# A change to a kernel

A Trainium2 kernel in Tile. Each change is traced through the code before it is run; then its result is given, and at the end why.

## The inputs

From the reference program:

~~~python
D_MODEL = 1024
BATCH = 1
SEQ = 2048
DEPTH = 2
DEC_BATCH = 8
DEC_SEQ = 1
PAST_LEN = 16384
PAGE_SIZE = 128
H_RET = 4
H_M = 4
HEAD_DIM = 128
W_RET = H_RET * HEAD_DIM
W_M = H_M * HEAD_DIM
D_MIX = W_RET + W_M
CONV_W = 4
CHUNK = 128
ROPE_BASE = 10000.0
LN_EPS = 1e-5
GN_EPS = 1e-5
ALPHA = (2 * DEPTH) ** 0.25
BETA = (8 * DEPTH) ** -0.25
N_IN = 4 * W_RET + 5 * W_M + 2 * H_M
SPLITS = [W_RET, 2 * W_RET, 3 * W_RET, 4 * W_RET,
          4 * W_RET + 2 * W_M, 4 * W_RET + 3 * W_M, 4 * W_RET + 4 * W_M,
          4 * W_RET + 5 * W_M, 4 * W_RET + 5 * W_M + H_M]
kernel_name = 'hymba_retention_mlstm_deepnorm_step'
F32 = jnp.float32
_drawn_inputs = setup_inputs
def setup_inputs(seed: int = 0) -> dict:
    key = jax.random.key(seed)
    ks = jax.random.split(key, 20)
    nrm = jax.random.normal
    return {
        'x_prompt': nrm(ks[0], (BATCH, SEQ, D_MODEL), F32),
        'x_sample': nrm(ks[1], (DEC_BATCH, DEC_SEQ, D_MODEL), F32),
        'state_ret': 0.5 * nrm(ks[2], (DEPTH, DEC_BATCH, H_RET, HEAD_DIM, HEAD_DIM), F32),
        'state_mlstm_C': 0.5 * nrm(ks[3], (DEPTH, DEC_BATCH, H_M, HEAD_DIM, HEAD_DIM), F32),
        'state_mlstm_n': 0.5 * nrm(ks[4], (DEPTH, DEC_BATCH, H_M, HEAD_DIM), F32),
        'state_mlstm_m': nrm(ks[5], (DEPTH, DEC_BATCH, H_M), F32),
        'state_conv': nrm(ks[6], (DEPTH, DEC_BATCH, CONV_W - 1, 2 * W_M), F32),
        'w_in': nrm(ks[7], (DEPTH, D_MODEL, N_IN), F32) * D_MODEL ** -0.5,
        'conv_w': nrm(ks[8], (DEPTH, CONV_W, 2 * W_M), F32) * CONV_W ** -0.5,
        'conv_b': 0.02 * nrm(ks[9], (DEPTH, 2 * W_M), F32),
        'b_i': 0.1 * nrm(ks[10], (DEPTH, H_M), F32),
        'b_f': jnp.linspace(3.0, 6.0, H_M, dtype=F32)[None, :] + 0.1 * nrm(ks[11], (DEPTH, H_M), F32),
        'g_ret': 1.0 + 0.02 * nrm(ks[12], (DEPTH, W_RET), F32),
        'g_m': 1.0 + 0.02 * nrm(ks[13], (DEPTH, W_M), F32),
        'w_out': nrm(ks[14], (DEPTH, D_MIX, D_MODEL), F32) * (D_MIX ** -0.5) * BETA,
        'ln_g': 1.0 + 0.02 * nrm(ks[15], (DEPTH, D_MODEL), F32),
        'ln_b': 0.02 * nrm(ks[16], (DEPTH, D_MODEL), F32),
    }
def setup_inputs(seed=0):
    import zlib
    import numpy as np
    out = dict(_drawn_inputs(seed))
    spreads = {}
    factors = {'g_ret': 27.816, 'g_m': 28.979}
    for name, (base, spread) in spreads.items():
        noise = np.random.default_rng([zlib.crc32(name.encode()), seed]).standard_normal(out[name].shape)
        drawn = base * np.exp(spread * noise) if base else spread * noise
        out[name] = __import__('jax').numpy.asarray(drawn.astype(out[name].dtype))
    for name, factor in factors.items():
        out[name] = (out[name] * factor).astype(out[name].dtype)
    return out
~~~

## The kernel

This version passes the check below. Parts that the changes do not touch are left out, as marked.

~~~python
from collections import deque
import numpy as np
import concourse.bass as bass
import concourse.tile as tile
from concourse import mybir
F32 = mybir.dt.float32
F32R = mybir.dt.float32r
AF = mybir.ActivationFunctionType
ALU = mybir.AluOpType
PSUM = bass.MemoryType.PSUM
DRAM = bass.MemoryType.DRAM
P = 128
D = 1024
NK = 8
SEQ = 2048
TB = 512
NCB = TB // P
NTB = SEQ // TB
H = 4
HD = 128
NS = 8
DEPTH = 2
ALPHA = float((2 * DEPTH) ** 0.25)
EPS = 1e-5
ORDER = ["R1", "V0", "Q0", "R2", "Q1", "V1", "Q2", "R0", "V2", "Q3", "R3", "V3"]
PAST_LEN = 16384
ISQ = float(HD ** -0.5)
GAM = [1.0 - 2.0 ** (-5.0 - h) for h in range(H)]
NSLOT = 10
NSTAGE = 9
SAMPLE_HEADS = {(0, 0): (0, 3), (1, 0): (1, 2), (1, 1): (0, 3), (2, 1): (1, 2)}
BLOCK = -1.0
SEM = 0.1
LOSLACK = 2.0
LEAD = 4
CUT = 832
LAT = {
    "VV": 0.05, "VA": 0.04, "VP": 0.06, "VG": 0.08, "VD": 0.1, "AV": 0.04, "AA": 0.05, "AP": 0.06, "AG": 0.08, "AD": 0.1,
    "GV": 0.04, "GA": 0.04, "GG": 0.08, "GP": 0.06, "GD": 0.1, "PV": 0.22, "PA": 0.22, "PG": 0.25, "PP": 0.0, "PD": 0.2,
    "DV": 0.05, "DA": 0.05, "DG": 0.08, "DP": 0.06, "DD": 0.05,
}
OVERLAP = dict(V=0.08, A=0.1, G=0.0)
MARGIN = 0.05
LEAST = dict(acc=2, pa=1, pb=1, pc=2)
MOST = dict(acc=3, pa=2, pb=2, pc=4)
class Sched:
    def __init__(self):
        self.t = 0.0
        self.free = dict(V=0.0, A=0.0, G=0.0, D=0.0)
        self.held = dict(V=deque(maxlen=12), G=deque(maxlen=12))
        self.wr = {}
        self.rd = {}
        self.al = {}
        self.keyed = set()
        self.rings = {}
        self.q = []
        self.bg = []
    def key(self, ap):
        name = ap.tensor.name
        return (name, ap.offset) if name in self.keyed else name
    def note_alloc(self, tag, bufs, ap):
        ring = self.rings.setdefault(tag, deque(maxlen=bufs))
        if len(ring) == bufs:
            self.al[ap.tensor.name] = self.idle(ring[0])
        ring.append(ap.tensor.name)
    def idle(self, name):
        return max(self.wr.get(name, (0.0,))[0], self.rd.get(name, 0.0), self.al.get(name, 0.0))
    def seen(self, key, eng):
        t, e = self.wr.get(key, (0.0, eng))
        return t + LAT[e + eng]
    def start(self, eng, out, ins, ready):
        t = ready
        for a in ins:
            t = max(t, self.seen(self.key(a), eng))
        k = self.key(out)
        return max(t, self.seen(k, eng), self.rd.get(k, 0.0), self.al.get(k, 0.0))
    def done(self, eng, out, ins, end):
        self.wr[self.key(out)] = (end, eng)
        for a in ins:
            k = self.key(a)
            self.rd[k] = max(self.rd.get(k, 0.0), end + SEM)
    def port(self, eng, s):
        for a, e in self.held["G" if eng == "V" else "V"]:
            if a <= s < e:
                s = e
        return s
    def op(self, eng, out, ins, dur, lock):
        s = self.start(eng, out, ins, self.free[eng])
        if lock:
            s = self.port(eng, s)
            self.held[eng].append((s, s + dur))
        self.free[eng] = s + dur - OVERLAP[eng]
        self.done(eng, out, ins, s + dur)
    def finish(self, eng, out, ins, dur, lock=False):
        s = self.start(eng, out, ins, self.free[eng])
        return (self.port(eng, s) if lock else s) + dur
    def at(self, *aps):
        t = 0.0
        for a in aps:
            t = max(t, self.seen(self.key(a), "P"))
        return t + MARGIN
    def add(self, gen):
        try:
            d = next(gen)
        except StopIteration:
            return
        self.q.append([d, gen])
    def pump(self):
        for f in self.bg:
# ... lines 110 to 122 left out
    def wait(self, cond):
        n = 0
        while not cond():
            self.t += 0.1
            self.pump()
            n += 1
            assert n < 5000, "schedule does not proceed"
def cols(ap):
    n = 1
    for s in ap.shape[1:]:
        n *= s
    return n
def cost(eng, name, out, ins, power=False):
    n = cols(ins[0]) if name in ("bn_stats", "reduce_sum") else cols(out)
    wide = sum(1 for a in ins if a.space != PSUM and (cols(a) > 1 or cols(out) == 1))
    local = all(a.space != PSUM for a in ins)
    ptr = sum(1 for a in ins[1:] if cols(a) == 1 and n > 1)
    if eng == "V":
        if name == "bn_aggr":
            return 0.18, False
        if name == "tensor_tensor_scan":
            return 0.2 + n / 480.0, False
        if name == "reciprocal":
            return 0.155 + n / 120.0, False
        copy = name == "tensor_copy" and local
        dur = 0.15 + 0.06 * min(ptr, 1) + n / (1920.0 if copy else 960.0)
        return dur, local and (wide > 1 or copy) and n > 1
    if eng == "A":
        base = 0.16 if name == "copy" and not local else 0.19 if name == "copy" else 0.205
        return base + (0.18 if ptr > 1 else 0.09 if ptr else 0.0) + n / 1200.0, False
    if name == "memset":
        return 0.13 + n / 400.0, False
    if name == "tensor_copy":
        return 0.18 + n / 400.0, True
    return (0.55 if power else 0.18 + n / 460.0), True
class Eng:
    def __init__(self, S, eng, kind):
        self.S, self.eng, self.kind = S, eng, kind
    def __getattr__(self, name):
        fn = getattr(self.eng, name)
        def call(*args, **kw):
            aps = [a for a in list(args) + list(kw.values()) if hasattr(a, "tensor")]
            out, ins = aps[0], aps[1:]
            power = self.kind == "G" and "pow" in str(kw.get("op", args[-1]))
            self.S.op(self.kind, out, ins, *cost(self.kind, name, out, ins, power))
            return fn(*args, **kw)
        return call
def build(tc, I, O):
    nc = tc.nc
    S = Sched()
    V, A, G = Eng(S, nc.vector, "V"), Eng(S, nc.scalar, "A"), Eng(S, nc.gpsimd, "G")
    pools = []
    def pool(name, space=None):
        cm = tc.tile_pool(name=name, bufs=1, space=space) if space is not None else tc.tile_pool(name=name, bufs=1)
        pools.append(cm)
        return cm.__enter__()
    sb = pool("sb")
    ps = pool("ps", PSUM)
    dr = pool("dr", DRAM)
    def st(shape, tag, bufs=1, dt=F32):
        t = sb.tile(shape, dt, tag=tag, name=tag, bufs=bufs)
        S.note_alloc(tag, bufs, t)
        return t
    def bank():
        free = [i for i in range(8) if i not in held]
        return min((S.idle(S.rings["bank%d" % i][0]) if "bank%d" % i in S.rings else 0.0, i) for i in free)
    def pt(tag):
        _, i = bank()
        t = ps.tile([P, 512], F32, tag="bank%d" % i, name=tag, bufs=1)
        S.note_alloc("bank%d" % i, 1, t)
        held[i] = t
        use[tag].append(t)
        return t
    use = dict(acc=[], pa=[], pb=[], pc=[], sT=[], kT=[], kk=[], srow=[])
    held = {}
    def full(tag):
        if len(use[tag]) >= MOST[tag]:
            return True
        others = sum(max(0, LEAST[o] - len(use[o])) for o in LEAST if o != tag)
        return 8 - len(held) <= others or bank()[0] > S.t
    def drop(tag, t):
        use[tag].remove(t)
        for i in [i for i in held if held[i] is t]:
            del held[i]
    def ldma(out, in_):
        size = 1
        for d in out.shape:
            size *= d
        s = max(S.free["D"], S.t) + 4.0 * size / 320e3
        S.free["D"] = s
        S.done("D", out, [in_], s + 2.0)
        nc.sync.dma_start(out=out, in_=in_)
    def tt(out, a, b, op, slack=0.0):
        v = S.finish("V", out, [a, b], *cost("V", "tensor_tensor", out, [a, b]))
        g = S.finish("G", out, [a, b], *cost("G", "tensor_tensor", out, [a, b]))
        (V if v + slack <= g else G).tensor_tensor(out, a, b, op)
    def cp(out, a):
        v = S.finish("V", out, [a], *cost("V", "tensor_copy", out, [a]))
        c = S.finish("A", out, [a], *cost("A", "copy", out, [a]))
        if c <= v + 0.2:
            A.copy(out, a)
        else:
            V.tensor_copy(out, a)
    def pe(out, lhsT, rhs, dur):
        ins = [a for a in (lhsT, rhs) if a.tensor.name not in S.keyed]
        k = S.key(out)
        t = max(S.t, S.rd.get(k, 0.0), S.al.get(k, 0.0))
        for a in ins:
            t = max(t, S.seen(S.key(a), "P"))
        S.t = t + dur
        S.done("P", out, ins, S.t)
    def mmr(out, lhsT, rhs, start, stop, beside=False):
        nc.tensor.matmul(out, lhsT=lhsT, rhs=rhs, start=start, stop=stop)
        pe(out, lhsT, rhs, 0.02 if beside else max(cols(rhs) / 2230.0, 0.11 * lhsT.shape[-1] / 128.0))
    def mmf(out, lhsT, rhs, start=True, stop=True, beside=False):
        nc.tensor.matmul(out, lhsT=lhsT, rhs=rhs, start=start, stop=stop)
        dur = max(cols(rhs) / 580.0, 0.26 * lhsT.shape[-1] / 128.0 if cols(rhs) < 16 else 0.22)
        pe(out, lhsT, rhs, 0.02 if beside else dur)
    def tr(out, in_, ident):
        nc.tensor.transpose(out, in_, ident)
        pe(out, in_, ident, 0.11)
# ... lines 244 to 247 left out
    mdec = [consts[:, (3 + h) * P:(4 + h) * P] for h in range(H)]
    vsc = [consts[:, 7 * P + h:7 * P + h + 1] for h in range(H)]
    epr = [consts[:, 7 * P + 4 + h:7 * P + 5 + h] for h in range(H)]
    ones = st([P, 1], "ones")
    mhalf = st([P, 1], "mhalf")
    epsc = st([P, 1], "epsc")
    zr = st([H, P], "zr")
    vones = [st([P, HD + 1], f"m_v{i}") for i in range(6)]
    fly = dict(R=0, M=0, v=0, tok=0, sy=0, lock=0, th=0, op=0)
    bmask = st([72, NS + P], "bmask")
    KR = st([72, P], "KR", dt=F32R)
    VR = st([72, P], "VR", dt=F32R)
# ... lines 260 to 264 left out
    cwt = [st([P, H, 2, 5], f"cw{l}") for l in range(DEPTH)]
    gb = [st([P, 8], f"gb{l}") for l in range(DEPTH)]
    gout = [st([P, NK], f"gout{l}") for l in range(DEPTH)]
    Sret = [[st([P, HD], f"S{l}{h}") for h in range(H)] for l in range(DEPTH)]
    CN = [[st([P, HD + 1], f"C{l}{h}") for h in range(H)] for l in range(DEPTH)]
# ... lines 270 to 272 left out
    x1d = [dr.tile([P, D], F32, tag=f"x1d{c}", name=f"x1d{c}", bufs=1) for c in range(NCB)]
    xs1d = dr.tile([NS, D], F32, tag="xs1d", name="xs1d", bufs=1)
    S.keyed.update((xh.tensor.name, xl.tensor.name))
    jobs = []
    first = {}
    lows = {}
    def grp(key, ap, n, scale=None, ks=range(NK)):
        first.setdefault(key, {})
        if key[1:] not in lows:
            tag = "low%d%s" % key[1:]
            lows[key[1:]] = dr.tile([NK, P, n], F32, tag=tag, name=tag, bufs=1)
        for k in ks:
            first[key][k] = len(jobs)
            jobs.append(("w", ap, k, n, scale, key))
    def xjob(b, c, halves=(0, 1)):
        for s in halves:
            first["x", b, c] = len(jobs)
            jobs.append(("x", I["xT"][b * NCB + c], s, 512, None, (b, c)))
# ... lines 291 to 323 left out
    L = dict(dma=0, split=0, inuse=0, need=0, staged=0)
    late = deque()
# ... lines 326 to 330 left out
    def samples_use(key):
        heads = SAMPLE_HEADS.get(key[0:2], ())
        if key[2][0] == "O":
            return len(heads) > 0 and 0 not in heads
        return int(key[2][1]) in heads
    def can_stage(n):
        ring = S.rings.get("stage", ())
        for i in range(n):
            q = L["staged"] + i
            if q >= NSTAGE and (q - NSTAGE not in done_with or S.idle(ring[i]) > S.t):
                return False
        return True
    def stage(src):
        t = st([P, 512], "stage", NSTAGE)
        ldma(out=t[:, 0:src.shape[-1]], in_=src)
        L["staged"] += 1
        return t, L["staged"] - 1
# ... lines 348 to 351 left out
        kind, ap, k, n, _, key = jobs[j]
# ... lines 353 to 373 left out
        def low():
            tt(lo, t, hi.bitcast(F32), ALU.subtract)
            done_with.add(q)
            phases[b, 0][("x", "xb")[k], c] = S.at(hi, lo)
        late.append((S.at(hi) - 0.1, low))
    def split_w(j):
        _, ap, k, n, sc, key = jobs[j]
# ... lines 381 to 399 left out
            def low():
                cp(lo, tl[:, 0:n])
                done_with.add(ql)
                wslot[j] = (hi, lo)
            late.append((S.at(tl), low))
            return
        def low():
            if sc is None:
                tt(lo, t[:, 0:n], hi.bitcast(F32), ALU.subtract, 0.0 if urgent else LOSLACK)
            else:
                V.scalar_tensor_tensor(lo, t[:, 0:n], g, hi.bitcast(F32), ALU.mult, ALU.subtract)
            if j not in raw:
                done_with.add(q)
            wslot[j] = (hi, lo)
            keep.append((S.at(lo), lows[key[1:]][k], lo.bitcast(F32)))
        late.append((S.at(hi) - 0.1, low))
    def loader():
        load()
        if keep and keep[0][0] <= S.t:
            _, dst, src = keep.popleft()
            ldma(out=dst, in_=src)
        if late and late[0][0] <= S.t:
            late.popleft()[1]()
        j = L["split"]
        if j >= L["dma"] or len(late) > 3 or S.t < S.at(stg[j][0][0]) or not (S.free["A"] <= S.t + 0.5 or j < L["need"] + 5):
            return
        (split_x if jobs[j][0] == "x" else split_w)(j)
    S.bg.append(loader)
    def until(t):
        while S.t < t:
            S.t = min(t, S.t + 0.1)
            S.pump()
    def slot(key, k):
        j = L["need"] = first[key][k]
        S.wait(lambda: j in wslot)
        return wslot[j]
    def free_slot(key, k):
        j = first[key][k]
        del wslot[j]
        freed.add(j)
        L["inuse"] -= 1
    def mmw(out, lhsT, rhs, w, start, stop):
        until(S.at(w))
        mmr(out, lhsT, rhs, start, stop)
        S.pump()
    def acc_tile():
        S.wait(lambda: not full("acc"))
        return pt("acc")
    def accum(key, out, c, n, last, c0=0):
        sl = slice(c * P, (c + 1) * P)
        ph = phases[key[0:2]]
# ... lines 451 to 462 left out
    def accum_w(key, out, c0, last):
        for k in range(NK):
            hi, lo = slot(key, k)
            mmw(out, hi[:, c0:c0 + P], xh[:, k, :], hi, k == 0, False)
            mmw(out, hi[:, c0:c0 + P], xl[:, k, :], hi, False, False)
            mmw(out, lo[:, c0:c0 + P], xh[:, k, :], lo, False, k == NK - 1)
            if last:
                free_slot(key, k)
            yield k
    def accum_q(key, out, t0, n):
        ph = phases[key[0:2]]
        if key[1:] == (0, ORDER[0]):
            for c in range(t0 // P, (t0 + n) // P):
                S.wait(lambda: ("xb", c) in ph)
                until(ph["xb", c])
        for k in range(NK):
            hi, lo = slot(key, k)
            mmw(out, hi[:, 384:512], xh[:, k, t0:t0 + n], hi, k == 0, False)
            mmw(out, hi[:, 384:512], xl[:, k, t0:t0 + n], hi, False, False)
            mmw(out, lo[:, 384:512], xh[:, k, t0:t0 + n], lo, False, k == NK - 1)
            yield k
# ... lines 484 to 498 left out
    def alone(part):
        make, end = part
        a = make()
        for _ in a[1]:
            pass
        end(a[0])
    def s_rows(key, n):
        b, l, g = key
        h = int(g[1])
        sp = samples[l]
        js = [first[key][k] for k in range(NK)]
        src, flag = (ysT, "yst") if g[0] == "O" else (xsT, "xs")
        yield S.t
        for r in range(2):
            group = js[4 * r:4 * r + 4]
            while (any(j not in raw or S.at(raw[j][0]) > S.t for j in group)
                   or r == 0 and (L["split"] <= js[2] or full("pc") or len(use["srow"]) >= 2 or flag not in sp)):
                yield BLOCK
            if r == 0:
                pc = pt("pc")
                rows = st([NS, 512], "srow", 2)
                use["srow"].append(rows)
            for i, j in enumerate(group):
                t, q = raw.pop(j)
                mmf(pc[32 * i:32 * i + NS, 0:n], src[:, 4 * r + i, :], t[:, 0:n], r == 0, r == 1, i > 0)
                if j in wslot or j in freed or key[0] > 0 and j < L["split"]:
                    done_with.add(q)
        yield S.t
        A.copy(rows[:, 0:n], pc[96:96 + NS, 0:n])
        yield S.at(rows)
        for i in (2, 1, 0):
            V.tensor_tensor(rows[:, 0:n], pc[32 * i:32 * i + NS, 0:n], rows[:, 0:n], ALU.add)
        drop("pc", pc)
        S.add(dict(R=s_ret, Q=s_conv, V=s_ml, O=s_out)[g[0]](sp, h, rows))
    def q_unit(ph, h, acc, t0, n):
        rq = ph["rq"].get(h)
        if rq is None:
            rq = ph["rq"][h] = st([P, TB], "r_q", 2)
        sl = slice(t0, t0 + n)
        cos, sin = ph["ropeT"][:, 0, sl], ph["ropeT"][:, 1, sl]
        while fly["th"]:
            yield BLOCK
        fly["th"] = 1
        t = st([P, TB], "c_th", 1)[:, 0:n]
        V.tensor_tensor(rq[:, sl], acc[:, 0:n], cos, ALU.mult)
        V.tensor_tensor(t[0:64], acc[64:128, 0:n], sin[64:128], ALU.mult)
        V.tensor_tensor(t[64:128], acc[0:64, 0:n], sin[0:64], ALU.mult)
        drop("acc", acc)
        yield S.at(t) - 0.3
        tt(rq[:, sl], rq[:, sl], t, ALU.add)
        fly["th"] = 0
        for c in range(t0 // P, (t0 + n) // P):
            ph["rq"][h, c] = rq[:, c * P:(c + 1) * P]
    def ret_unit(ph, h, c, acc):
        b, l = ph["b"], ph["l"]
        cos = ph["rope"][:, 0, c, :]
        sin = ph["rope"][:, 1, c, :]
        fly["R"] += 1
        e = st([P, 384], "r_e", 2)
        cp(e, acc[:, 0:384])
        drop("acc", acc)
        yield S.at(e)
        rot = st([P, P], "r_rot", 4)
        t2 = st([P, P], "r_t2", 2)
        V.scalar_tensor_tensor(t2[:, 0:64], e[:, 64:128], -1.0, sin, ALU.mult, ALU.mult)
        tt(t2[:, 64:128], e[:, 0:64], sin, ALU.mult)
        tt(rot.rearrange("p (a d) -> p a d", a=2), e[:, 0:P].rearrange("p (a d) -> p a d", a=2),
           cos.unsqueeze(1).to_broadcast([P, 2, 64]), ALU.mult)
        gate = st([P, HD], "r_g", 4)
        A.activation(gate, e[:, 256:384], AF.Tanh, scale=0.5)
        vv = st([P, HD], "r_v", 4)
        A.mul(vv, e[:, 128:256], vsc[h])
        yield min(S.at(rot, t2), S.t + 0.6)
        tt(rot, rot, t2, ALU.add)
        V.scalar_tensor_tensor(gate, gate, 1.0, e[:, 256:384], ALU.add, ALU.mult)
        yield S.at(rot)
        while full("pa") or len(use["kT"]) >= 2:
            yield BLOCK
        pa = pt("pa")
        tr(pa[:, 0:P], rot, ident)
        kT = st([P, P], "r_kT", 2)
        use["kT"].append(kT)
        cp(kT, pa[:, 0:P])
        yield S.at(kT)
        while len(use["sT"]) >= 3 or (h, c) not in ph["rq"] or S.at(ph["rq"][h, c]) > S.t:
            yield BLOCK
        qT = ph["rq"][h, c]
        mmf(pa[:, 256:384], kT, qT)
        drop("kT", kT)
        sT = st([P, P], "sT", 3)
        use["sT"].append(sT)
        V.tensor_tensor(sT, pa[:, 256:384], mdec[h], ALU.mult)
        drop("pa", pa)
        yield S.at(sT, vv)
        start = b == 0 and c == 0
        Sx = Sret[l][h]
        while full("pb") or ph["rs"][h] != c or (not start and S.at(Sx) > S.t):
            yield BLOCK
        pb = pt("pb")
        mmf(pb[:, 256:384], rot, vv)
        mmf(pb[:, 0:P], sT, vv, True, start)
        if not start:
            mmf(pb[:, 0:P], qT, Sx, False, True)
        drop("sT", sT)
        stt = st([P, 6], "bst", 3)
        mv = st([P, 2], "bmv", 3)
        fac = st([P, 1], "fac", 3)
        V.bn_stats(stt, pb[:, 0:P])
        V.bn_aggr(mv, stt)
        if start:
            V.tensor_copy(Sx, pb[:, 256:384])
        else:
            V.scalar_tensor_tensor(Sx, Sx, float(GAM[h] ** P), pb[:, 256:384], ALU.mult, ALU.add)
        ph["rs"][h] = c + 1
        if (b, c) == (NTB - 1, NCB - 1):
            ldma(out=O["ret_p"][l, h], in_=Sx)
        yield S.at(mv)
        G.tensor_tensor(fac, mv[:, 1:2], epr[h], ALU.add)
        G.tensor_tensor(fac, fac, mhalf, ALU.pow)
        yield S.at(fac)
        A.mul(gate, gate, fac)
        yield S.at(gate)
        V.scalar_tensor_tensor(ph["y"][c][:, h * HD:(h + 1) * HD], pb[:, 0:P], mv[:, 0:1], gate,
                               ALU.subtract, ALU.mult)
        drop("pb", pb)
        ph["yr"][c] += 1
        fly["R"] -= 1
    def conv_unit(ph, h, which, acc):
        b, l = ph["b"], ph["l"]
        U = st([P, TB + 3], "c_U", 2)
        hl = halo[l][:, h, which, :]
        cp(U[:, 3:TB + 3], acc)
        drop("acc", acc)
        if b == 0:
            G.memset(U[:, 0:3], 0.0)
# ... lines 634 to 642 left out
        a = st([P, TB], "c_q" if which == 0 else "c_k", 1)
        A.activation(a, U[:, 3:TB + 3], AF.Identity, bias=cw[:, 4:5], scale=cw[:, 3:4])
        for j in range(3):
            yield S.at(a) - 0.3
            V.scalar_tensor_tensor(a, U[:, j:j + TB], cw[:, j:j + 1], a, ALU.mult, ALU.add)
        yield S.at(a)
        while fly["th"]:
            yield BLOCK
        fly["th"] = 1
        th = st([P, TB], "c_th", 1)
        A.activation(th, a, AF.Tanh, scale=0.5)
        yield S.at(th) - 0.2
        V.scalar_tensor_tensor(a, th, 1.0, a, ALU.add, ALU.mult)
        fly["th"] = 0
        ph["qk"][h, which] = a
        if which == 0:
            return
        yield S.t + 0.2
        while h not in ph["rows"] or S.at(*ph["rows"][h]) > S.t:
            yield BLOCK
        qt, arg = ph["rows"][h]
        wc = st([P, NCB], "c_wc", 2)
        V.tensor_copy(wc, qt.rearrange("p (c t) -> p c t", t=P)[:, :, P - 1])
        tt(qt, qt, ph["qk"][h, 0], ALU.mult)
        yield S.t + 0.2
        arg3 = arg.rearrange("p (c t) -> p c t", t=P)
        tt(arg3, neg.unsqueeze(1).to_broadcast([P, NCB, P]), arg3, ALU.subtract)
        yield S.at(arg, a)
        ph["mh"][h] = (ph["qk"][h, 0], a, qt, wc, arg)
    def rows_unit(ph, h):
        while not ph["gates"] or h > 0 and ph["ms"][h - 1] < NCB:
            yield BLOCK
        qt = st([P, TB], "c_qt", 1)
        arg = st([P, TB], "c_arg", 1)
        for t, src in ((qt, ph["wid"]), (arg, ph["Md"])):
            ldma(out=t, in_=src[h:h + 1, :].to_broadcast([P, TB]))
        ph["rows"][h] = (qt, arg)
    def log_sigmoid(out, f, shape, tag):
        def tmp(i):
            return st(shape, f"{tag}{i}", 1)
        ab, e, r, s2, q = tmp(0), tmp(1), tmp(2), tmp(3), tmp(4)
        V.scalar_tensor_tensor(ab, f, -1.0, f, ALU.mult, ALU.max)
        A.activation(e, ab, AF.Exp, scale=-1.0)
# ... lines 686 to 695 left out
    def gates_unit(ph):
# ... lines 697 to 703 left out
        pc = pt("pc")
# ... lines 705 to 714 left out
        V.tensor_copy(bL, pc[0:H, 32:32 + NCB])
        drop("pc", pc)
        ph["u"] = u
        yield S.at(u)
        while full("pc"):
            yield BLOCK
        pc = pt("pc")
# ... lines 722 to 727 left out
        for c in range(NCB):
            sl = slice(c * P, (c + 1) * P)
            V.tensor_tensor_scan(Mr[:, sl], zr, pc[0:H, sl], mp[:, c:c + 1], ALU.add, ALU.max)
            dst = mp[:, c + 1:c + 2] if c + 1 < NCB else mcar[l]
            V.tensor_tensor(dst, Mr[:, (c + 1) * P - 1:(c + 1) * P], bL[:, c:c + 1], ALU.add)
        drop("pc", pc)
        yield S.at(Mr, mp)
        ph["Md"] = dr.tile([H, TB], F32, tag="Md", name="Md", bufs=2)
# ... lines 736 to 738 left out
        pc = pt("pc")
# ... lines 740 to 742 left out
        for c in range(NCB):
            sl = slice(c * P, (c + 1) * P)
            A.activation(wi[:, sl], Mr[:, sl], AF.Exp, bias=mp[:, c:c + 1], scale=-1.0)
        emt = st([P, NCB, H], "g_emt", 2)
        V.tensor_tensor(emt, pc[:, 0:nn].rearrange("p (c h) -> p c h", h=H), bcol, ALU.add)
        drop("pc", pc)
        yield S.at(wi, emt)
        A.activation(emt, emt, AF.Exp, scale=-1.0)
        ph["wid"] = dr.tile([H, TB], F32, tag="wid", name="wid", bufs=2)
        ldma(out=ph["wid"], in_=wi)
        ph["emt"] = emt
        yield S.at(ph["wid"], ph["Md"], emt)
        ph["gates"] = True
        if b == NTB - 1:
            ldma(out=O["m_p"][l], in_=mcar[l])
    def m_unit(ph, h, c, acc):
        b, l = ph["b"], ph["l"]
        w0 = 264 if h == 0 else 256
        fly["M"] += 1
        e = st([P, 264], "m_e", 2)
        v1 = vones[fly["v"] % 6]
        fly["v"] += 1
        A.copy(e[:, 0:w0], acc[:, 0:w0])
        A.copy(v1[:, 0:HD], acc[:, w0:w0 + HD])
        drop("acc", acc)
        yield S.at(e)
        gt = st([P, 256], "m_t", 2)
        A.activation(gt, e[:, 0:256], AF.Tanh, scale=0.5)
        if h == 0:
            V.tensor_tensor(ph["G"][:, c, :], e[:, 256:264], gb[l], ALU.add)
            if c == NCB - 1:
                S.add(gates_unit(ph))
        yield S.at(gt)
        gate = st([P, HD], "m_g", 6)
        V.scalar_tensor_tensor(gate, gt[:, P:2 * P], 1.0, e[:, P:2 * P], ALU.add, ALU.mult)
        V.scalar_tensor_tensor(gate, gt[:, 0:P], 1.0, gate, ALU.add, ALU.mult)
        while h not in ph["mh"] or full("pa") or len(use["sT"]) >= 3 or len(use["kk"]) >= 2:
            yield BLOCK
        qp, kp, qt, wc, arg = ph["mh"][h]
        sl = slice(c * P, (c + 1) * P)
        W = st([P, P], "m_W", 2)
        A.activation(W, arg[:, sl], AF.Exp, bias=ph["u"][:, c, h:h + 1])
        pa = pt("pa")
        tr(pa[:, 0:P], kp[:, sl], ident)
        mmf(pa[:, P:2 * P], kp[:, sl], qp[:, sl])
        sT = st([P, P], "sT", 3)
        use["sT"].append(sT)
        kk = st([P, P], "m_kk", 2)
        use["kk"].append(kk)
        yield S.at(W)
        V.scalar_tensor_tensor(sT, pa[:, P:2 * P], 0.25 * ISQ, W, ALU.mult, ALU.mult)
        V.tensor_scalar(kk, pa[:, 0:P], W[:, P - 1:P], 0.25 * ISQ, ALU.mult, ALU.mult)
        drop("pa", pa)
        yield S.at(sT, kk)
        start = b == 0 and c == 0
        C = CN[l][h]
        while full("pb") or ph["ms"][h] != c or (not start and S.at(C) > S.t):
            yield BLOCK
        pb = pt("pb")
        mmf(pb[:, 256:256 + HD + 1], kk, v1)
        mmf(pb[:, 0:HD + 1], sT, v1, True, start)
        if not start:
            mmf(pb[:, 0:HD + 1], qt[:, sl], C, False, True)
        drop("kk", kk)
        drop("sT", sT)
        stt = st([P, 6], "bst", 3)
        mv = st([P, 2], "bmv", 3)
        fac = st([P, 1], "fac", 3)
        rd = st([P, 1], "rd", 3)
        V.bn_stats(stt, pb[:, 0:HD])
        V.scalar_tensor_tensor(rd, pb[:, HD:HD + 1], -1.0, ph["emt"][:, c, h:h + 1], ALU.mult, ALU.max)
        V.tensor_tensor(rd, rd, pb[:, HD:HD + 1], ALU.max)
        V.bn_aggr(mv, stt)
        V.reciprocal(rd, rd)
        V.tensor_scalar(fac, mv[:, 1:2], rd, rd, ALU.mult, ALU.mult)
        if start:
            V.tensor_copy(C, pb[:, 256:256 + HD + 1])
        else:
            V.scalar_tensor_tensor(C, C, wc[:, c:c + 1], pb[:, 256:256 + HD + 1], ALU.mult, ALU.add)
        ph["ms"][h] = c + 1
        if (b, c) == (NTB - 1, NCB - 1):
            V.tensor_scalar(C, C, 2.0, None, ALU.mult)
            ldma(out=O["CN_p"][l, h], in_=C)
        yield S.at(fac)
        G.tensor_tensor(fac, fac, epsc, ALU.add)
        G.tensor_tensor(fac, fac, mhalf, ALU.pow)
        G.tensor_tensor(fac, fac, rd, ALU.mult)
        yield S.at(fac)
        A.mul(gate, gate, fac)
        yield S.at(gate)
        V.scalar_tensor_tensor(ph["y"][c][:, (H + h) * HD:(H + h + 1) * HD], pb[:, 0:HD], mv[:, 0:1], gate,
                               ALU.subtract, ALU.mult)
        drop("pb", pb)
        ph["ym"][c] += 1
        fly["M"] -= 1
    def to_operand(src, c, flag, scope, ready=None):
        done = []
        while ready is None and fly["op"]:
            yield BLOCK
        fly["op"] += ready is None
        for s in range(2):
            while full("pc") or (ready is not None and not ready(s)) or S.at(src) > S.t:
                yield BLOCK
            pc = pt("pc")
            for k in range(4):
                kk = 4 * s + k
                tr(pc[:, k * P:(k + 1) * P], src[:, kk * P:(kk + 1) * P], ident)
            hi = xh[:, 4 * s:4 * s + 4, c * P:(c + 1) * P]
            lo = xl[:, 4 * s:4 * s + 4, c * P:(c + 1) * P]
            pv = pc.rearrange("p (k t) -> p k t", t=P)
            cp(hi, pv)
            done.append((hi, lo, pv, pc))
            if ready is not None or s == 1:
                yield S.at(hi) - 0.1
                for hi, lo, pv, pc in done:
                    V.tensor_tensor(lo, pv, hi.bitcast(F32), ALU.subtract)
                    drop("pc", pc)
                if s == 0:
                    done = []
            else:
                yield S.t + 0.2
        fly["op"] -= ready is None
        scope[flag] = S.at(*[d[1] for d in done])
    def wait_x(ph, c):
        if ("x", ph["b"], c) in first and ph["l"] == 0:
            L["need"] = first["x", ph["b"], c]
        S.wait(lambda: ("x", c) in ph)
        until(ph["x", c])
    def norm_unit(ph, c, nxt):
        b, l = ph["b"], ph["l"]
        r, bst = ph["r"][c], ph["bst"][c]
        mv = st([P, 2], "l_mv", 2)
        fac = st([P, 2], "l_fac", 2)
        last = (b, l) == (NTB - 1, DEPTH - 1)
        fast = (b, l) == (NTB - 1, DEPTH - 1)
        cut = CUT if last else 832
        lnt = ph["ln"]
        V.bn_aggr(mv, bst if last and c == NCB - 1 else bst[:, 0:2, :])
        if fast:
            V.scalar_tensor_tensor(r[:, 0:cut], r[:, 0:cut], mv[:, 0:1], lnt[:, 0, 0:cut], ALU.subtract, ALU.mult)
        yield S.at(mv) - 0.1
        G.tensor_tensor(fac[:, 0:1], mv[:, 1:2], epsc, ALU.add)
        G.tensor_tensor(fac[:, 0:1], fac[:, 0:1], mhalf, ALU.pow)
        yield S.at(fac) - 0.1
        V.scalar_tensor_tensor(fac[:, 1:2], mv[:, 0:1], -1.0, fac[:, 0:1], ALU.mult, ALU.mult)
        yield S.at(fac) - 0.2
        dst = O["y"][(b * NCB + c) * P:(b * NCB + c + 1) * P, :] if l == DEPTH - 1 else x1d[c]
        if fast:
            A.activation(r[:, cut:D], r[:, cut:D], AF.Identity, bias=fac[:, 1:2], scale=fac[:, 0:1])
            V.scalar_tensor_tensor(r[:, 0:cut], r[:, 0:cut], fac[:, 0:1], lnt[:, 1, 0:cut], ALU.mult, ALU.add)
            G.tensor_tensor(r[:, cut:D], r[:, cut:D], lnt[:, 0, cut:D], ALU.mult)
            if last:
                ldma(out=dst[:, 0:cut], in_=r[:, 0:cut])
            G.tensor_tensor(r[:, cut:D], r[:, cut:D], lnt[:, 1, cut:D], ALU.add)
            if last:
                ldma(out=dst[:, cut:D], in_=r[:, cut:D])
        else:
            for s in range(2):
                q = slice(512 * s, 512 * s + 512)
                A.activation(r[:, q], r[:, q], AF.Identity, bias=fac[:, 1:2], scale=fac[:, 0:1])
            for w, op in ((0, ALU.mult), (1, ALU.add)):
                yield S.at(r) - 0.6
                for s in range(2):
                    q = slice(512 * s, 512 * s + 512)
                    while l == DEPTH - 1 and min(S.free["V"], S.free["G"] + 0.6) > S.t + 0.3:
                        yield BLOCK
                    tt(r[:, q], r[:, q], lnt[:, w, q], op)
        yield S.at(r)
        if not last:
            ldma(out=dst, in_=r)
        if l < DEPTH - 1:
            for d in to_operand(r, c, ("x", c), nxt):
                yield d
        fly["tok"] -= 1
    def s_norm(pb, y, gate, epst, rd=None):
        stt = st([NS, 6], "s_st", 1)
        mv = st([NS, 2], "s_mv", 1)
        fac = st([NS, 1], "s_fac", 1)
        V.bn_stats(stt, pb)
        V.bn_aggr(mv, stt)
        if rd is not None:
            V.tensor_scalar(mv[:, 1:2], mv[:, 1:2], rd, rd, ALU.mult, ALU.mult)
        yield S.at(mv)
        G.tensor_tensor(fac, mv[:, 1:2], epst, ALU.add)
        G.tensor_tensor(fac, fac, mhalf[0:NS, :], ALU.pow)
        if rd is not None:
            G.tensor_tensor(fac, fac, rd, ALU.mult)
        G.tensor_tensor(gate, gate, fac.to_broadcast([NS, HD]), ALU.mult)
        yield S.at(gate)
        V.scalar_tensor_tensor(y, pb, mv[:, 0:1], gate, ALU.subtract, ALU.mult)
    def s_attn(qrow, qT, St, o, scale):
        while full("pc") or S.at(St) > S.t:
            yield BLOCK
        pc = pt("pc")
# ... lines 937 to 948 left out
    def s_pair(krow, vrow):
        A.copy(KR[0:NS, :], krow)
        A.copy(VR[0:NS, :], vrow)
        A.copy(KR[32:32 + NS, :], krow)
        A.copy(VR[64:64 + NS, :], vrow)
        yield S.at(KR, VR) - 0.1
        V.tensor_tensor(KR[64:64 + NS, :], krow, KR[0:NS, :].bitcast(F32), ALU.subtract)
        V.tensor_tensor(VR[32:32 + NS, :], vrow, VR[0:NS, :].bitcast(F32), ALU.subtract)
    def s_outer(half):
        Vm = st([72, 4, HD], "s_Vm", 1, F32R)
        tt(Vm, VR.bitcast(F32).unsqueeze(1).to_broadcast([72, 4, HD]),
           bmask[:, 4 * half:4 * half + 4].unsqueeze(2).to_broadcast([72, 4, HD]), ALU.mult)
        yield S.at(Vm)
        while full("pc"):
            yield BLOCK
        pc = pt("pc")
        mmr(pc, KR, Vm.rearrange("p b e -> p (b e)"), True, True)
        drop("pc", pc)
        yield pc
    def s_lock(ph):
        while fly["lock"]:
            yield BLOCK
        fly["lock"] = 1
        if "ys" not in ph:
            while fly["sy"]:
                yield BLOCK
            ph["ys"] = st([NS, D], "s_y", 1)
# ... lines 976 to 982 left out
        cos = rope_s[:, 0, :]
        sin = rope_s[:, 1, :]
        rot = st([NS, 256], "s_rot", 1)
        t2 = st([NS, 256], "s_t2", 1)
# ... lines 987 to 997 left out
        gate = st([NS, HD], "s_g", 1)
# ... lines 999 to 1005 left out
        V.reduce_sum(dot, prod, axis=mybir.AxisListType.X)
# ... lines 1007 to 1034 left out
        pc = pt("pc")
# ... lines 1036 to 1048 left out
        A.activation(t, a, AF.Tanh, scale=0.5)
# ... lines 1050 to 1056 left out
        pc = pt("pc")
# ... lines 1058 to 1064 left out
    def s_gates(ph, rows):
# ... lines 1066 to 1070 left out
        W = st([NS, 4, H], "s_W", 1)
# ... lines 1072 to 1087 left out
        pc = pt("pc")
# ... lines 1089 to 1096 left out
        w0 = 264 if h == 0 else 256
# ... lines 1098 to 1108 left out
        gt = st([NS, 256], "s_t2", 1)
        A.activation(gt, rows[:, 0:256], AF.Tanh, scale=0.5)
        gate = st([NS, HD], "s_mg", 1)
# ... lines 1112 to 1155 left out
    def s_operand(src, scope, flag):
# ... lines 1157 to 1159 left out
        pc = pt("pc")
# ... lines 1161 to 1165 left out
        else:
            V.tensor_tensor(ysT, pv, gout[scope["l"]].unsqueeze(2).to_broadcast([P, NK, NS]), ALU.mult)
        drop("pc", pc)
        yield S.at(xsT, ysT)
        scope[flag] = True
    def s_out(ph, n2, rows):
        l = ph["l"]
        q = slice(512 * n2, 512 * n2 + 512)
        if n2 == 0:
            ph["rs"] = st([NS, D], "s_y", 1)
            fly["sy"] = 1
            ldma(out=ph["rs"], in_=I["xs"] if l == 0 else xs1d)
        rs = ph["rs"]
        yield S.at(rs, rows)
        V.scalar_tensor_tensor(rs[:, q], rs[:, q], ALPHA, rows, ALU.mult, ALU.add)
        drop("srow", rows)
        if n2 == 1:
            while "ln" not in ph:
                yield BLOCK
            S.add(s_final(ph, rs, samples[l + 1] if l + 1 < DEPTH else None))
    def s_final(ph, r, nxt):
        l = ph["l"]
        bst = st([NS, 2, 6], "s_st2", 1)
        mv = st([NS, 2], "s_mv", 1)
        fac = st([NS, 1], "s_fac", 1)
        for s in range(2):
            V.bn_stats(bst[:, s, :], r[:, 512 * s:512 * s + 512])
        V.bn_aggr(mv, bst)
        G.tensor_tensor(fac, mv[:, 1:2], epsc[0:NS, :], ALU.add)
        G.tensor_tensor(fac, fac, mhalf[0:NS, :], ALU.pow)
        V.tensor_scalar(r, r, mv[:, 0:1], fac, ALU.subtract, ALU.mult)
        V.tensor_tensor(r, r, ph["ln"][0:NS, 0, :], ALU.mult)
        V.tensor_tensor(r, r, ph["ln"][0:NS, 1, :], ALU.add)
        yield S.at(r)
        if l == DEPTH - 1:
            ldma(out=O["ysamp"], in_=r)
            fly["sy"] = 0
            return
        ldma(out=xs1d, in_=r)
        for d in s_operand(r, nxt, "xs"):
            yield d
        fly["sy"] = 0
    phases = {}
    for b in range(NTB):
        for l in range(DEPTH):
            phases[b, l] = dict(b=b, l=l, gates=False, qk={}, rq={}, mh={}, rows={}, rs=[0] * H, ms=[0] * H, yr=[0] * NCB, ym=[0] * NCB, xf=[False] * NCB, o1=[False] * NCB,
                                y={}, r={}, bst={})
    samples = [dict(l=l, sqk={}, sW=None, sd=0) for l in range(DEPTH)]
    ropes = {}
    def phase(b, l):
        ph = phases[b, l]
        nxt = phases.get((b, l + 1) if l + 1 < DEPTH else (b + 1, 0))
        sp = samples[l]
        heads = SAMPLE_HEADS.get((b, l), ())
        last_heads = len(heads) > 0 and 0 not in heads
        ph["rope"], ph["ropeT"] = ropes[b]
        ph["G"] = st([P, NCB, 8], "g_G", 1)
        for c in range(NCB):
            ph["y"][c] = None
        if 0 in heads:
            def sbuf_unit():
                while L["dma"] < 2 * NK:
                    yield BLOCK
                sp["sbuf"] = st([P, H, 2, 3, NS], "s_buf", 1)
                ldma(out=sp["sbuf"], in_=I["sbufT"][l])
                for j in range(2):
                    ldma(out=O["conv_s"][l, :, :, j, :], in_=I["sbuf"][l, :, :, j + 1, :])
            S.add(sbuf_unit())
        if last_heads:
            def ysg():
                while sp["sd"] < 2 * H:
                    yield BLOCK
                for d in s_operand(sp["ys"], sp, "yst"):
                    yield d
            S.add(ysg())
        def yt(c):
            def ready(half):
                return ph["xf"][c] and (ph["yr"] if half == 0 else ph["ym"])[c] == H
            yield S.t
            for d in to_operand(ph["y"][c], c, ("yt", c), ph, ready):
                yield d
            r = st([P, D], "tok", NCB)
            ldma(out=r, in_=I["x"][(b * NCB + c) * P:(b * NCB + c + 1) * P, :] if l == 0 else x1d[c])
            ph["r"][c] = r
            ph["bst"][c] = st([P, 4, 6], "l_bst", NCB)
        for g in ORDER:
# ... lines 1252 to 1259 left out
                def part(w):
                    def make():
                        acc = acc_tile()
                        return acc, accum_w(key, acc, w * P, w == 1)
                    return make, lambda acc: S.add(conv_unit(ph, h, w, acc))
# ... lines 1265 to 1268 left out
            def part(c):
                def make():
                    wait_x(ph, c)
                    acc = acc_tile()
                    return acc, accum(key, acc[:, 0:n], c, n, c == NCB - 1)
                def end(acc):
                    if ph["y"][c] is None:
                        S.wait(lambda: fly["tok"] < NCB)
                        fly["tok"] += 1
                        ph["y"][c] = st([P, D], "tok", NCB)
                    ph["xf"][c] = g == ORDER[-1]
                    if g[0] == "R":
                        S.wait(lambda: fly["R"] < 4)
                        S.add(ret_unit(ph, h, c, acc))
                    else:
                        S.wait(lambda: fly["M"] < 6)
                        S.add(m_unit(ph, h, c, acc))
                return make, end
            def qpart(t0, tn):
                def make():
                    for c in range(t0 // P, (t0 + tn) // P):
                        wait_x(ph, c)
                    acc = acc_tile()
                    return acc, accum_q(key, acc[:, 0:tn], t0, tn)
                return make, lambda acc: S.add(q_unit(ph, h, acc, t0, tn))
# ... lines 1294 to 1397 left out
    def table(pos):
        ang = (pos.astype(np.float32)[:, None] * inv[None, :]).astype(np.float64)
        return np.stack([np.cos(ang), np.sin(ang)]).astype(np.float32)
    rope = table(np.arange(SEQ)).reshape(2, NTB, NCB, P, half).transpose(1, 3, 0, 2, 4)
    cT, sT = table(np.arange(SEQ)).transpose(0, 2, 1)
# ... lines 1403 to 1409 left out
    return dict(consts=consts, rope=rope, ropeT=ropeT, rope_s=rope_s, bmask=bmask)
def layouts(a):
    W = H * HD
# ... lines 1413 to 1417 left out
    def cols(i):
        return w[..., i * W:(i + 1) * W].reshape(DEPTH, P, NK, H, HD)
    def heads(ids):
        return np.concatenate([cols(i) for i in ids], axis=-1).transpose(0, 3, 1, 2, 4)
# ... lines 1422 to 1440 left out
OUTS = dict(
# ... lines 1442 to 1445 left out
def kernel(**inputs):
# ... lines 1447 to 1451 left out
    arrays, I, O = {}, {}, {}
    for name, arr in host.items():
        arr = np.ascontiguousarray(arr)
        arrays[f"in_{name}"] = arr
        I[name] = nc.dram_tensor(f"in_{name}", arr.shape, mybir.dt.from_np(arr.dtype), kind="ExternalInput").ap()
    for name, shape in OUTS.items():
        O[name] = nc.dram_tensor(f"out_{name}", shape, F32, kind="ExternalOutput").ap()
# ... lines 1459 to 1474 left out
~~~

## The check

Each version is built for the chip and then run in the instruction-level simulator with its race detector on. The run must end, and the outputs must be finite and agree with the reference within bounds. A version can fail by a data race, a semaphore race, a deadlock, NaN or inf, wrong values, a read of memory that it has not written, or a refusal by the build. The simulator fills memory that was never written with NaN and refuses most reads of bytes that still belong to an earlier tile. Tile gives a tile its slot at its first write; tiles of one tag take their slots in the order in which the code first writes them, while other ready work may be reordered; a deadlock over slots is found when the kernel is built. The race detector takes semaphore waits and drains, with what follows from them, as order. Queue order serves between TensorE's matmuls and transposes, except in the row-tile case below; on another engine it does not order a compute instruction's write after an earlier compute instruction's read, whatever the distance. It also counts as data races, when nothing orders them, two engines on one PSUM bank and 32-partition quadrant, reads included; two matmuls from different row tiles of one tiling mode into one bank and quadrant; and two Pool instructions in which different Q7 cores both read or both write the same 16 partitions, the cores being counted from each operand's start partition. A wait on an engine's compute instruction covers its earlier compute instructions. Most reads of SBUF or PSUM bytes last written under another tensor's name are refused, padding included.

## Change 1, to the kernel above

~~~diff
--- before.py
+++ after.py
@@ -27,7 +27,7 @@
 ISQ = float(HD ** -0.5)
 GAM = [1.0 - 2.0 ** (-5.0 - h) for h in range(H)]
 NSLOT = 10
-NSTAGE = 9
+NSTAGE = 10
 SAMPLE_HEADS = {(0, 0): (0, 3), (1, 0): (1, 2), (1, 1): (0, 3), (2, 1): (1, 2)}
 BLOCK = -1.0
 SEM = 0.1
@@ -41,13 +41,14 @@
 }
 OVERLAP = dict(V=0.08, A=0.1, G=0.0)
 MARGIN = 0.05
+GLATE = 0.3
 LEAST = dict(acc=2, pa=1, pb=1, pc=2)
 MOST = dict(acc=3, pa=2, pb=2, pc=4)
 class Sched:
     def __init__(self):
         self.t = 0.0
         self.free = dict(V=0.0, A=0.0, G=0.0, D=0.0)
-        self.held = dict(V=deque(maxlen=12), G=deque(maxlen=12))
+        self.book = dict(V=deque(maxlen=16), G=deque(maxlen=16))
         self.wr = {}
         self.rd = {}
         self.al = {}
@@ -80,15 +81,33 @@
             k = self.key(a)
             self.rd[k] = max(self.rd.get(k, 0.0), end + SEM)
     def port(self, eng, s):
-        for a, e in self.held["G" if eng == "V" else "V"]:
-            if a <= s < e:
-                s = e
+        for b in self.book["G" if eng == "V" else "V"]:
+            if b[2] and b[0] <= s < b[1]:
+                s = b[1]
         return s
+    def push(self, eng, s, end):
+        late = [b for b in self.book[eng] if b[2] and s < b[0] < end]
+        if not late:
+            return
+        first = min(b[0] for b in late)
+        d = end - first
+        for b in self.book[eng]:
+            if b[0] >= first:
+                k = b[3]
+                if self.wr.get(k) == (b[1], eng):
+                    self.wr[k] = (b[1] + d, eng)
+                b[0] += d
+                b[1] += d
+                for k in b[4]:
+                    self.rd[k] = max(self.rd.get(k, 0.0), b[1] + SEM)
+        self.free[eng] += d
     def op(self, eng, out, ins, dur, lock):
         s = self.start(eng, out, ins, self.free[eng])
         if lock:
             s = self.port(eng, s)
-            self.held[eng].append((s, s + dur))
+            self.push("G" if eng == "V" else "V", s, s + dur)
+        if eng in self.book:
+            self.book[eng].append([s, s + dur, lock, self.key(out), [self.key(a) for a in ins]])
         self.free[eng] = s + dur - OVERLAP[eng]
         self.done(eng, out, ins, s + dur)
     def finish(self, eng, out, ins, dur, lock=False):
@@ -193,7 +212,7 @@
         held[i] = t
         use[tag].append(t)
         return t
-    use = dict(acc=[], pa=[], pb=[], pc=[], sT=[], kT=[], kk=[], srow=[])
+    use = dict(acc=[], pa=[], pb=[], pc=[], sT=[], kT=[], kk=[], srow=[], t2=[], gt=[])
     held = {}
     def full(tag):
         if len(use[tag]) >= MOST[tag]:
@@ -215,7 +234,7 @@
     def tt(out, a, b, op, slack=0.0):
         v = S.finish("V", out, [a, b], *cost("V", "tensor_tensor", out, [a, b]))
         g = S.finish("G", out, [a, b], *cost("G", "tensor_tensor", out, [a, b]))
-        (V if v + slack <= g else G).tensor_tensor(out, a, b, op)
+        (V if v + slack <= g + GLATE else G).tensor_tensor(out, a, b, op)
     def cp(out, a):
         v = S.finish("V", out, [a], *cost("V", "tensor_copy", out, [a]))
         c = S.finish("A", out, [a], *cost("A", "copy", out, [a]))
@@ -552,25 +571,28 @@
     def ret_unit(ph, h, c, acc):
         b, l = ph["b"], ph["l"]
         cos = ph["rope"][:, 0, c, :]
-        sin = ph["rope"][:, 1, c, :]
         fly["R"] += 1
-        e = st([P, 384], "r_e", 2)
-        cp(e, acc[:, 0:384])
-        drop("acc", acc)
-        yield S.at(e)
+        while "sins" not in ph or len(use["t2"]) >= 2:
+            yield BLOCK
+        sin = ph["sins"][:, :, c, :]
+        gate = st([P, HD], "r_g", 4)
+        vv = st([P, HD], "r_v", 4)
         rot = st([P, P], "r_rot", 4)
         t2 = st([P, P], "r_t2", 2)
-        V.scalar_tensor_tensor(t2[:, 0:64], e[:, 64:128], -1.0, sin, ALU.mult, ALU.mult)
-        tt(t2[:, 64:128], e[:, 0:64], sin, ALU.mult)
-        tt(rot.rearrange("p (a d) -> p a d", a=2), e[:, 0:P].rearrange("p (a d) -> p a d", a=2),
-           cos.unsqueeze(1).to_broadcast([P, 2, 64]), ALU.mult)
-        gate = st([P, HD], "r_g", 4)
-        A.activation(gate, e[:, 256:384], AF.Tanh, scale=0.5)
-        vv = st([P, HD], "r_v", 4)
-        A.mul(vv, e[:, 128:256], vsc[h])
-        yield min(S.at(rot, t2), S.t + 0.6)
+        use["t2"].append(t2)
+        rv = rot.rearrange("p (a d) -> p a d", a=2)
+        tv = t2.rearrange("p (a d) -> p a d", a=2)
+        kv = acc[:, 0:P].rearrange("p (a d) -> p a d", a=2)
+        A.mul(vv, acc[:, 128:256], vsc[h])
+        A.activation(gate, acc[:, 256:384], AF.Tanh, scale=0.5)
+        yield S.at(gate) - 0.2
+        V.scalar_tensor_tensor(gate, gate, 1.0, acc[:, 256:384], ALU.add, ALU.mult)
+        V.tensor_tensor(rv, kv, cos.unsqueeze(1).to_broadcast([P, 2, 64]), ALU.mult)
+        V.tensor_tensor(tv, kv[:, ::-1, :], sin, ALU.mult)
+        drop("acc", acc)
+        yield S.at(rot, t2) - 0.1
         tt(rot, rot, t2, ALU.add)
-        V.scalar_tensor_tensor(gate, gate, 1.0, e[:, 256:384], ALU.add, ALU.mult)
+        drop("t2", t2)
         yield S.at(rot)
         while full("pa") or len(use["kT"]) >= 2:
             yield BLOCK
@@ -613,7 +635,7 @@
         if (b, c) == (NTB - 1, NCB - 1):
             ldma(out=O["ret_p"][l, h], in_=Sx)
         yield S.at(mv)
-        G.tensor_tensor(fac, mv[:, 1:2], epr[h], ALU.add)
+        tt(fac, mv[:, 1:2], epr[h], ALU.add)
         G.tensor_tensor(fac, fac, mhalf, ALU.pow)
         yield S.at(fac)
         A.mul(gate, gate, fac)
@@ -759,23 +781,25 @@
         b, l = ph["b"], ph["l"]
         w0 = 264 if h == 0 else 256
         fly["M"] += 1
-        e = st([P, 264], "m_e", 2)
+        while len(use["gt"]) >= 2:
+            yield BLOCK
         v1 = vones[fly["v"] % 6]
         fly["v"] += 1
-        A.copy(e[:, 0:w0], acc[:, 0:w0])
+        gt = st([P, 256], "m_t", 2)
+        use["gt"].append(gt)
         A.copy(v1[:, 0:HD], acc[:, w0:w0 + HD])
-        drop("acc", acc)
-        yield S.at(e)
-        gt = st([P, 256], "m_t", 2)
-        A.activation(gt, e[:, 0:256], AF.Tanh, scale=0.5)
+        A.activation(gt, acc[:, 0:256], AF.Tanh, scale=0.5)
+        yield S.at(gt) - 0.2
+        gate = st([P, HD], "m_g", 6)
+        V.scalar_tensor_tensor(gate, gt[:, P:2 * P], 1.0, acc[:, P:2 * P], ALU.add, ALU.mult)
         if h == 0:
-            V.tensor_tensor(ph["G"][:, c, :], e[:, 256:264], gb[l], ALU.add)
+            V.tensor_tensor(ph["G"][:, c, :], acc[:, 256:264], gb[l], ALU.add)
             if c == NCB - 1:
                 S.add(gates_unit(ph))
-        yield S.at(gt)
-        gate = st([P, HD], "m_g", 6)
-        V.scalar_tensor_tensor(gate, gt[:, P:2 * P], 1.0, e[:, P:2 * P], ALU.add, ALU.mult)
+        drop("acc", acc)
+        yield S.at(gate) - 0.2
         V.scalar_tensor_tensor(gate, gt[:, 0:P], 1.0, gate, ALU.add, ALU.mult)
+        drop("gt", gt)
         while h not in ph["mh"] or full("pa") or len(use["sT"]) >= 3 or len(use["kk"]) >= 2:
             yield BLOCK
         qp, kp, qt, wc, arg = ph["mh"][h]
@@ -811,10 +835,10 @@
         rd = st([P, 1], "rd", 3)
         V.bn_stats(stt, pb[:, 0:HD])
         V.scalar_tensor_tensor(rd, pb[:, HD:HD + 1], -1.0, ph["emt"][:, c, h:h + 1], ALU.mult, ALU.max)
-        V.tensor_tensor(rd, rd, pb[:, HD:HD + 1], ALU.max)
+        V.scalar_tensor_tensor(rd, rd, 1e18, pb[:, HD:HD + 1], ALU.min, ALU.max)
         V.bn_aggr(mv, stt)
-        V.reciprocal(rd, rd)
-        V.tensor_scalar(fac, mv[:, 1:2], rd, rd, ALU.mult, ALU.mult)
+        V.scalar_tensor_tensor(rd, rd, EPS, rd, ALU.mult, ALU.mult)
+        V.tensor_tensor(fac, mv[:, 1:2], rd, ALU.add)
         if start:
             V.tensor_copy(C, pb[:, 256:256 + HD + 1])
         else:
@@ -824,9 +848,7 @@
             V.tensor_scalar(C, C, 2.0, None, ALU.mult)
             ldma(out=O["CN_p"][l, h], in_=C)
         yield S.at(fac)
-        G.tensor_tensor(fac, fac, epsc, ALU.add)
         G.tensor_tensor(fac, fac, mhalf, ALU.pow)
-        G.tensor_tensor(fac, fac, rd, ALU.mult)
         yield S.at(fac)
         A.mul(gate, gate, fac)
         yield S.at(gate)
@@ -871,8 +893,8 @@
     def norm_unit(ph, c, nxt):
         b, l = ph["b"], ph["l"]
         r, bst = ph["r"][c], ph["bst"][c]
-        mv = st([P, 2], "l_mv", 2)
-        fac = st([P, 2], "l_fac", 2)
+        mv = st([P, 2], "l_mv", NCB)
+        fac = st([P, 2], "l_fac", NCB)
         last = (b, l) == (NTB - 1, DEPTH - 1)
         fast = (b, l) == (NTB - 1, DEPTH - 1)
         cut = CUT if last else 832
@@ -1219,6 +1241,16 @@
         heads = SAMPLE_HEADS.get((b, l), ())
         last_heads = len(heads) > 0 and 0 not in heads
         ph["rope"], ph["ropeT"] = ropes[b]
+        if l == 0:
+            def sins_unit():
+                while S.key(ph["rope"]) not in S.wr or S.at(ph["rope"]) > S.t:
+                    yield BLOCK
+                sins = st([P, 2, NCB, 64], "sins", 1)
+                V.tensor_scalar(sins[:, 0], ph["rope"][:, 1], -1.0, None, ALU.mult)
+                A.copy(sins[:, 1], ph["rope"][:, 1])
+                for d in range(DEPTH):
+                    phases[b, d]["sins"] = sins
+            S.add(sins_unit())
         ph["G"] = st([P, NCB, 8], "g_G", 1)
         for c in range(NCB):
             ph["y"][c] = None
~~~

### Trace

**Step 1. The hunks in order.**
- `NSTAGE` 9→10: tag "stage" ([P,512] F32) gains one slot.
- `GLATE`, `held`→`book`, `port`, `push`, `op`: Python timing model.
- `use` gains `t2` and `gt`; `tt` compares with `g + GLATE`.
- `ret_unit`: tag `r_e` goes; vv, gate, rot and t2 are made straight from the PSUM `acc`; reads `ph["sins"]`; new wait on `use["t2"]`.
- `fac` in `ret_unit`: `G.tensor_tensor` becomes `tt`.
- `m_unit` head: tag `m_e` goes; v1, gt, gate and `G` are read from `acc`; wait on `use["gt"]`.
- `m_unit` tail: the reciprocal is replaced by `EPS*rd*rd`; two Pool ops go.
- `norm_unit`: `l_mv`, `l_fac` 2→4 slots.
- `phase`: new tile "sins" [P,2,4,64], one slot, written by `sins_unit`.

**Step 2. Space.** Added: stage 2048 B, sins 2·4·64·4 = 2048 B, and two extra slots each of two [P,2] tags, 32 B before padding. Removed: `r_e` 2·1536 = 3072 B, `m_e` 2·1056 = 2112 B. The net is about −1 KiB, so SBUF does not grow even with small-tile padding.

**Step 3. Timing model.** Does `push` corrupt anything? Book entries are lists `[s, end, lock, key, keys]`. In `push`, `self.wr.get(k) == (b[1], eng)` is tested before `b[1] += d`, so the latest write moves with its op. For engine A, `if eng in self.book` is false and `cost` returns lock False, so `push` is never called with A. `d = end - first` is positive and finite because `s < b[0] < end`. Predicted times follow, and with them the V/G choice and the order of issue. Each `tt` call seen has SBUF operands only (`rot,t2`, `mv,epr`, `lo,t,hi` among them), so Pool never meets PSUM. All of those start at partition 0, so the Q7 cores line up.

**Step 4. Stage ring.** `can_stage` uses `q - NSTAGE` and `ring[i]`, and `stage` calls `st(..., NSTAGE)`. All three follow the constant. For q = 10 the guard looks at q = 0, which is the ring's oldest. Consistent.

**Step 5. `ret_unit` values.** `kv = acc[:,0:P]` seen as [P,2,64]; `kv[:, ::-1, :]` gives (k2, k1). `sins[:,0]` is −sin and `sins[:,1]` is sin. So t2 = (−k2·sin, k1·sin), equal to the removed pair. rot = k·cos + t2. Gate is tanh(g/2), then (gate+1)·g, read from `acc[:,256:384]`, as before. Shapes: `ph["sins"][:, :, c, :]` is [P,2,64], which matches. Each Vector instruction has a single PSUM tensor input. The negative outer step is an ordinary access-pattern step for the engine, and it stays inside the row. Whether the builder's slicing takes `::-1` cannot be read from the printed lines, so it remains a small build risk.

**Step 6. PSUM sharing.** Can ScalarE and VectorE meet on the acc bank? `A.mul`, `A.activation` and then three V reads are all on one tensor, and Tile serialises two engines on one bank within a tensor. The bank is reused only after `drop("acc", acc)`, which stands after the last read `V.tensor_tensor(tv, ...)`. In `m_unit` the drop follows the gate and the `ph["G"]` reads; the v1 copy of columns 264:392 is issued earlier. So a later tile of "bankN" is written only after all readers are issued.

**Step 7. Slots of t2, rot, gate, vv.** Four units fly at most (`fly["R"] < 4`), with rot, gate and vv at 4 slots each. t2 has 2: the third unit stays at `len(use["t2"]) >= 2` until a `drop("t2", t2)` that follows t2's last read. The holder's progress needs only V, A and time, not an acc bank, so no cycle arises. If two units write rot in swapped order, four slots still cover four live tiles.

**Step 8. gt and m_g.** The holder drops gt before the `while h not in ph["mh"]` wait, so it cannot wait on gates while keeping gt. `m_g` has 6 slots for at most 6 units. Closed.

**Step 9. v1 rotation.** `fly["v"]` is now taken after the gt wait, so could a slot be overwritten while still needed? v1 is last read at `mmf(pb[:, 0:HD+1], sT, v1, ...)`, gated by `ph["ms"][h] != c`, so reads go in chunk order, and head h+1 waits for `ms[h-1] == NCB`. If units pass the gt wait in creation order, the unit six back has read v1 once any of the six has finished. A swap needs a unit blocked at the gt wait while a later one passes it first. `pump` is left out. Units are mostly created one accumulation or more apart (8·3 matmuls, about 4 µs), while gt is held for about a microsecond, so a swap is unlikely.

**Step 10. Gates.** `gates_unit` is added when c = 3 has written `ph["G"][:,3,:]`. Chunk 2's write occurs earlier, and gt does not hold it back, since it is freed by V ops alone. All four columns are therefore written first.

**Step 11. sins lifetime.** One slot, rewritten at each `(b,0)`. Trip b=0: `sins_unit` waits for the rope's entry in `S.wr`; R1 units wait at `"sins" not in ph`. That needs the rope to be loaded through the modelled DMA; the lines are left out. Phase (0,1) reuses the tile because both depths are assigned. Trip b=1: the first write needs all reads of the old sins to be already issued. The last readers are the R3 units of (0,1). V3 follows R3 in `ORDER`, four accumulations or about 16 µs, and a `ret_unit` reads sins within a microsecond or two of starting. `braid` and `start_unit` are unseen, but a late R3 reader would have to outlast V3. The last trip, b=3, is the same.

**Step 12. Writers of sins.** V writes `sins[:,0]` and A writes `sins[:,1]`; both halves are complete before `phases[b, d]["sins"]` is set. `tensor_scalar(..., -1.0, None, ALU.mult)` has the same form as the `C` scaling by 2.0. No unwritten byte is read.

**Step 13. mLSTM normaliser.** Old: r = 1/R with R = max(|d|, emt), and the factor is r·(var·r²+eps)^−½ = (var + eps·R²)^−½. New: rd = max(min(R', 1e18), d), then `(rd*EPS)*rd`, then var + that, then pow −½. This is the same quantity. The largest value is 1e18·1e-5·1e18 = 1e31, which is finite. Where emt exceeds 1e18 both forms give an output near zero. `epsc` also serves the layer norms, whose eps is 1e-5, equal to `EPS`. The final `rd` multiply goes with it, rightly. `bn_aggr(mv, stt)` precedes the use of `mv[:,1:2]`.

**Step 14. Retention fac and norm tiles.** `tt(fac, mv[:,1:2], epr[h])` may land on V; the following G pow is ordered by Tile's dependency. Four slots for `l_mv` and `l_fac` only loosen reuse.

**Step 15. Weighing.** No certain fault is found. The remaining risks are the negative slice at build, the hidden rope bookkeeping that feeds `sins_unit`, and the sins rewrite across blocks. The riskiest new access is the R3 unit's read of the single-slot sins near a block boundary; `ORDER`, placing V3 after R3, closes it in practice. The forecast is a pass.

Verdict before the run: it passes the check (chance of passing: 80 in 100).

### Result

The version passed the check.

## Why change 1 passed

A near version deadlocked:

~~~text
DeadlockException: Deadlock detected!
Tile l_mv_23669 (needed by I-23671, InstBNStatsAggregate from kernel.py::187) is waiting for a slot of tag 'l_mv' (without tag= or offset=, a tile's tag is its name) of pool 'sb' (bufs=2); all of that tag's slots are held by l_mv_23585, l_mv_23624.
Tile stage_23728 (needed by I-23729, InstDMACopy from kernel.py::233) is waiting for a slot of tag 'stage' (without tag= or offset=, a tile's tag is its name) of pool 'sb' (bufs=10); all of that tag's slots are held by stage_23598, stage_23631, stage_23662, stage_23664, stage_23691, stage_23693, stage_23702, stage_23708, stage_23720, stage_23725.
[cut]
~~~

From that version to this one (the hunks that bear on the fault; 6 others are left out):

~~~diff
--- before.py
+++ after.py
@@ -886,6 +894,6 @@
         b, l = ph["b"], ph["l"]
         r, bst = ph["r"][c], ph["bst"][c]
-        mv = st([P, 2], "l_mv", 2)
-        fac = st([P, 2], "l_fac", 2)
+        mv = st([P, 2], "l_mv", NCB)
+        fac = st([P, 2], "l_fac", NCB)
         last = (b, l) == (NTB - 1, DEPTH - 1)
         fast = (b, l) == (NTB - 1, DEPTH - 1)
~~~

The easiest place to break was `norm_unit`. Each call writes a new `mv` with `V.bn_aggr`, yields, and reads it again later for `fac[:, 1:2]`. With two slots, a third unit can issue its `bn_aggr` before the code has issued the first unit's last read of `mv`. The message shows this shape: `l_mv_23669`, needed by an InstBNStatsAggregate, waits while `l_mv_23585` and `l_mv_23624` hold both slots. Likely the freeing reads stand behind that instruction in V's order. The full `stage` ring is likely the same jam further on, but the message is cut.

This version writes `st([P, 2], "l_mv", NCB)` and the same for `l_fac`. A token is taken behind `S.wait(lambda: fly["tok"] < NCB)` and returned only by `fly["tok"] -= 1` at the end of `norm_unit`. So at most four norm units live at once, and four slots cover them in any interleaving.

The deciding rule is in the message and the code: a slot stays held until its tile's accesses are done, first writes of one tag follow code order, and the build deadlocks when the accesses that would free the slot stand behind the waiting write in an engine's fixed order. The kernel before change 1 also had two slots. Only timing kept a third unit out there, since no printed guard does. The near version differs elsewhere too, and a run with this change alone was not made (not run).

On a chip. No chip run of this version is shown, and a pass in the simulator leaves that open.

The trace in hindsight. The forecast was right, but the trace passed over the place where the near version died.

Step 14 says four slots "only loosen reuse". They remove a slot cycle that two slots allow, and the bound of four from `fly["tok"]` was never counted. Step 7 says the holder needs "only V, A and time"; its last operation is `tt(rot, rot, t2, ALU.add)`, which may go to Pool. Step 10 says gt "is freed by V ops alone"; the tanh on A and two yields come first. Step 9 says head h+1 waits for `ms[h-1]`; in `rows_unit` head h waits for `ph["ms"][h - 1]`, so head h+1 waits for `ms[h]`.

The space sum of step 2 recounts to −1056 B. Steps 9 and 11 lean on the unseen `pump`, `braid` and `start_unit` and on estimated times. The result settles the build doubt over `::-1` and the hidden rope bookkeeping.

To carry over. When a change shifts the timing of interleaved generators, count for each tag how many units can be between a tile's first write and its last read, and compare that with `bufs`. A bound that is to hold in any interleaving must come from the code, from a guard such as `fly["tok"]`, not from usual timing.
